# Trace of the product of two matrices, for eight batches

A Trainium2 kernel in Tile, and a series of changes to it. Each change is traced through the code, then its result is given.

For each of eight batches the kernel transposes `a` on the tensor engine into `at` through three PSUM slots and sums the elementwise product of `at` with the rows of `b` in `rows_b`. Each batch has 26 tiles: the scalar engine empties 20 of them and the vector engine 6, and the semaphores `free`, `for_scalar`, `for_vector` and `moved` pass slots and loads between engines. GpSimd issues casting loads, reusing `rows_b` first for part of `a` and then for `b`, and `product` and `for_vector` gate each reuse. In the last batch `b` arrives in ten pieces, and the tensor engine shares the work by accumulating 128-wide blocks into `trace_ps`, whose diagonal the vector engine extracts. Per-partition sums are contracted with `ones` into `total`, reduced to `result` and stored by the sync engine.

## The reference

~~~python
import numpy as np
def setup_inputs():
    B, N = 8, 2176
    return {
        "a": np.random.randn(B, N, N).astype(np.float32),
        "b": np.random.randn(B, N, N).astype(np.float32),
    }
def reference(a, b):
    prod = np.matmul(a, b)
    traces = np.diagonal(prod, axis1=1, axis2=2).sum(axis=-1)
    return traces.astype(np.float32)
import numpy as _np_drawn
_drawn = setup_inputs
def setup_inputs():
    _np_drawn.random.seed(228853995)
    return _drawn()
~~~

## The kernel

This version passes the check below.

~~~python
from contextlib import ExitStack
import concourse.bass as bass
import concourse.tile as tile
from concourse import mybir
from concourse.ordered_engine_set import OrderedEngineSet
from concourse._compat import with_exitstack
class Counted:
    def __init__(self, nc, name):
        self.sem, self.count = nc.alloc_semaphore(name), 0
    def by(self, ins, n=1):
        ins.then_inc(self.sem, n)
        self.count += n
        return self.count
@with_exitstack
def kernel_body(
    ctx: ExitStack,
    tc: tile.TileContext,
    a: bass.AP,
    b: bass.AP,
    out: bass.AP,
):
    nc = tc.nc
    P = 128
    BATCH, N, N2 = a.shape
    assert N == N2 and N % P == 0
    NT = N // P
    SIX, FIVE = 6, 5
    TWICE = 2 * SIX
    assert TWICE + FIVE == NT
    LAST = BATCH - 1
    FIRST = 2
    bf16 = mybir.dt.bfloat16
    f32 = mybir.dt.float32
    MUL, ADD = mybir.AluOpType.mult, mybir.AluOpType.add
    SLOTS = 3
    ON_TENSOR, TAKEN, CLOSE = 4, 3, 6
    SHARE = N - ON_TENSOR * P
    def sbuf(name, shape, dtype):
        return nc.alloc_sbuf_tensor(name, shape, dtype).ap()
    def psum(name, shape):
        return nc.alloc_psum_tensor(name, shape, f32).ap()
    at = sbuf("at", [P, NT, N], bf16)
    a_six = sbuf("a_six", [P, TWICE, N], bf16)
    rows_b = sbuf("rows_b", [P, NT, N], bf16)
    five, b_six = rows_b[:, 0:FIVE, :], rows_b[:, FIVE:, :]
    identity32 = sbuf("identity32", [P, P], f32)
    identity16 = sbuf("identity16", [P, P], bf16)
    ones = sbuf("ones", [P, 1], f32)
    sums = sbuf("sums", [P, TAKEN * BATCH], f32)
    late = sbuf("late", [P, 8], f32)
    ends = sbuf("ends", [P, 2], f32)
    diagonal = sbuf("diagonal", [P, P], bf16)
    result = sbuf("result", [P, BATCH], f32)
    slots = [psum(f"aT{k}", [P, 8, P]) for k in range(SLOTS)]
    trace_ps = psum("trace", [P, 4 * P])[:, 0:P]
    total = psum("total", [P, 4 * P])[0:1, 0:TAKEN * BATCH]
    groups = [(0, SIX, FIVE), (SIX * P, SIX, FIVE + SIX), (TWICE * P, FIVE, 0)]
    def tiles_of(rows, start, m):
        words = rows.bitcast(f32)
        dst = at[:, :, start:start + P * m].rearrange("q v (p r) -> q v p r", r=m)
        pairs, singles = [], []
        for first, bm, v in groups:
            if bm % 2 == 0:
                for t in range(bm // 2):
                    pairs.append((v + 2 * t, first // 2 + t, bm // 2))
            else:
                singles += [(v + r, first + r, bm) for r in range(bm)]
        for v, c0, step in pairs:
            yield (
                [(f32, r, words[:, r, c0:c0 + step * (P - 1) + 1:step]) for r in range(m)],
                dst[:, v:v + 2, :, :],
                lambda ps: ps[:, 0:m, :].bitcast(bf16).rearrange("q r (p s) -> q s p r", s=2),
            )
        each = 16 // m
        for at0 in range(0, len(singles), each):
            some = singles[at0:at0 + each]
            yield (
                [
                    (bf16, n * m + r, rows[:, r, c0:c0 + step * (P - 1) + 1:step])
                    for n, (_, c0, step) in enumerate(some) for r in range(m)
                ],
                dst[:, some[0][0]:some[0][0] + len(some), :, :],
                lambda ps, k=len(some): ps.bitcast(bf16).rearrange("q a b -> q (a b)")[
                    :, 0:k * m * P
                ].rearrange("q (n r p) -> q n p r", r=m, p=P),
            )
    six_tiles = [
        t for g in range(2)
        for t in tiles_of(a_six[:, g * SIX:(g + 1) * SIX, :], g * SIX * P, SIX)
    ]
    five_tiles = list(tiles_of(five, TWICE * P, FIVE))
    tiles = five_tiles + six_tiles
    EACH, HEAD = len(tiles), len(five_tiles)
    NECK = HEAD + len(six_tiles) // 2
    on_vector = [n for n in range(EACH) if n % 4 == 3]
    on_scalar = [n for n in range(EACH) if n not in on_vector]
    assert HEAD - 1 in on_vector and on_scalar[-1] == EACH - 1
    UPTO_HEAD = 1 + on_vector.index(HEAD - 1)
    def flat(t):
        return t.rearrange("p r k -> p (r k)")
    def six(src):
        return src[0:TWICE * P, :].rearrange("(g p r) k -> p g (r k)", g=2, r=SIX)
    def rows_of(src, start, m, r0, r1):
        return src[start:start + P * m, :].rearrange("(p r) k -> p (r k)", r=m)[:, r0 * N:r1 * N]
    by_twos = "p (g r) k -> p g (r k)"
    class Piece:
        def __init__(self, v0, v1, lo=0, hi=N):
            self.v0, self.v1, self.lo, self.hi = v0, v1, lo, hi
            start, m, base = next(g for g in groups if g[2] <= v0 < g[2] + g[1])
            r0, r1 = v0 - base, v1 - base
            assert r1 <= m and (v1 - v0 == 1 or (lo, hi) == (0, N))
            self.dst = flat(rows_b[:, v0:v1, :])[:, lo:hi + (v1 - v0 - 1) * N]
            src = b[LAST, start:start + P * m, :].rearrange("(p r) k -> p (r k)", r=m)
            self.src = src[:, r0 * N + lo:(r1 - 1) * N + hi]
    END = NT - 1
    pieces = [
        Piece(0, 5), Piece(5, 9), Piece(9, 11), Piece(11, 13), Piece(13, 14), Piece(14, 15),
        Piece(15, 16), Piece(END, NT, 6 * P, N), Piece(END, NT, 2 * P, 6 * P), Piece(END, NT, 0, 2 * P),
    ]
    whole = [piece for piece in pieces if piece.v1 < NT]
    long, middle, short = pieces[len(whole):]
    def counted(name):
        return Counted(nc, name)
    def semaphore(name):
        return nc.alloc_semaphore(name)
    d_a6, d_a5, d_b6, d_b5 = (counted(f"load_{x}") for x in ("a6", "a5", "b6", "b5"))
    d_a12, d_row = counted("load_a12"), counted("load_row")
    d_late = [counted(f"late{n}") for n in range(len(pieces))]
    zeros, ready, rounded = counted("zeros"), counted("ready"), counted("rounded")
    moved, clear = semaphore("moved"), semaphore("clear")
    for_scalar, for_vector = semaphore("for_scalar"), semaphore("for_vector")
    free = [semaphore(f"free{k}") for k in range(SLOTS)]
    uses = [len(range(k, EACH, SLOTS)) for k in range(SLOTS)]
    landed = semaphore("landed")
    scalar_done, vector_done = counted("scalar_done"), counted("vector_done")
    product, added = counted("product"), counted("added")
    parts, summed, resulted = counted("parts"), counted("summed"), counted("resulted")
    stored = counted("stored")
    gp, act, sp, dve, pe = nc.gpsimd, nc.scalar, nc.sync, nc.vector, nc.tensor
    words = flat(b_six[:, 0:2 * FIRST, :].bitcast(f32))
    def fetch(count, dst, src):
        count.by(gp.dma_start(out=dst, in_=src), 16)
    for r, issuer in enumerate((act, sp)):
        load = issuer.dma_start(
            out=words[:, r * N:(r + 1) * N], in_=rows_of(a[0], TWICE * P, FIVE, r, r + 1),
        )
        tc.no_tile_sem_insts.add(load.ins.name)
        d_row.by(load, 16)
    tc.close()
    tc.compile()
    fetch(d_a5, flat(five[:, FIRST:, :]), rows_of(a[0], TWICE * P, FIVE, FIRST, FIVE))
    fetch(d_a6, a_six.rearrange(by_twos, g=2), six(a[0]))
    for k in range(SLOTS):
        sp.sem_inc(free[k], 1 + uses[k])
    sp.sem_inc(clear)
    for n in range(BATCH):
        sp.wait_ge(d_a5.sem, 16 * (n + 1))
        if n == 0:
            sp.wait_ge(rounded.sem, 1)
        sp.sem_inc(moved)
        sp.wait_ge(d_a6.sem, 16 * (n + 1))
        sp.sem_inc(moved)
        if n == LAST:
            sp.wait_ge(d_a12.sem, 16)
        sp.sem_inc(moved)
    for k, piece in enumerate(whole):
        sp.wait_ge(d_late[k].sem, 16)
        sp.sem_inc(landed, piece.v1 - piece.v0)
    for n in range(BATCH):
        if n == 0:
            gp.wait_ge(zeros.sem, 2)
            for t in (identity32, identity16):
                ready.by(gp.affine_select(
                    out=t, in_=t, compare_op=mybir.AluOpType.not_equal, fill=1.0, base=0,
                    pattern=[[-1, P]], channel_multiplier=1,
                ))
        else:
            gp.wait_ge(product.sem, 2 * n - 1)
            fetch(d_a5, flat(five), rows_of(a[n], TWICE * P, FIVE, 0, FIVE))
            gp.wait_ge(scalar_done.sem, n)
            if n < LAST:
                fetch(d_a6, a_six.rearrange(by_twos, g=2), six(a[n]))
            else:
                for g, load in enumerate((d_a6, d_a12)):
                    fetch(
                        load, flat(a_six[:, g * SIX:(g + 1) * SIX, :]),
                        rows_of(a[n], g * SIX * P, SIX, 0, SIX),
                    )
        gp.wait_ge(for_vector, len(on_vector) * n + UPTO_HEAD)
        if n < LAST:
            fetch(d_b5, flat(five), rows_of(b[n], TWICE * P, FIVE, 0, FIVE))
            if n:
                gp.wait_ge(product.sem, 2 * n)
            fetch(d_b6, b_six.rearrange(by_twos, g=2), six(b[n]))
            continue
        for k, piece in enumerate(pieces):
            if k == 1:
                gp.wait_ge(product.sem, 2 * n)
            fetch(d_late[k], piece.dst, piece.src)
    act.wait_ge(d_row.sem, 16 * FIRST)
    rounded.by(act.copy(out=flat(five[:, 0:FIRST, :]), in_=words))
    with nc.Fori(0, BATCH, engines=OrderedEngineSet([act.engine])):
        act.wait_ge(clear, 1).then_inc(clear, -1)
        for k, t in enumerate(on_scalar):
            _, dst, view = tiles[t]
            act.wait_ge(for_scalar, 1 + k)
            ins = act.copy(out=dst, in_=view(slots[t % SLOTS]))
            ins.then_inc(free[t % SLOTS] if t != on_scalar[-1] else scalar_done.sem, 1)
        act.wait_ge(for_scalar, len(on_scalar)).then_inc(for_scalar, -len(on_scalar))
    ready.by(dve.memset(ones, 1.0))
    for t in (identity32, identity16):
        zeros.by(dve.memset(t, 0.0))
    zeros.by(dve.memset(diagonal, 0.0))
    dve.memset(sums, 0.0)
    def multiply_reduce(x, y, acc, out=None):
        return dve.tensor_tensor_reduce(
            out=x if out is None else out, in0=x, in1=y, scale=1.0, scalar=0.0,
            op0=MUL, op1=ADD, accum_out=acc,
        )
    once = nc.alloc_register(dve.engine, "once")
    dve.reg_mov(once, 1)
    with nc.Fori(
        0, dve.snap(once, min_val=1, max_val=BATCH), engines=OrderedEngineSet([dve.engine]),
        hint_back_edge=True,
    ):
        for n in range(BATCH):
            for k, t in enumerate(on_vector):
                _, dst, view = tiles[t]
                if k == 0 and n:
                    dve.wait_ge(product.sem, 2 * n).then_inc(clear, 1)
                dve.wait_ge(for_vector, len(on_vector) * n + k + 1)
                ins = dve.tensor_copy(out=dst, in_=view(slots[t % SLOTS]))
                if t != on_vector[-1]:
                    ins.then_inc(free[t % SLOTS], 1)
                else:
                    vector_done.by(ins)
            dve.wait_ge(vector_done.sem, n + 1).then_inc(free[on_vector[-1] % SLOTS], 1)
            dve.wait_ge(scalar_done.sem, n + 1).then_inc(free[on_scalar[-1] % SLOTS], 1)
            if n == LAST:
                continue
            for k, (load, t, v0) in enumerate(((d_b5, five, 0), (d_b6, b_six, FIVE))):
                dve.wait_ge(load.sem, 16 * (n + 1))
                product.by(multiply_reduce(
                    flat(at[:, v0:v0 + t.shape[1], :]), flat(t), sums[:, TAKEN * n + k:TAKEN * n + k + 1],
                ))
        taken = TAKEN * LAST
        for k, piece in enumerate(pieces):
            if piece is middle:
                continue
            if piece is whole[-1]:
                dve.wait_ge(parts.sem, k)
                parts.by(dve.reduce_sum(
                    out=sums[:, taken:taken + 1], in_=late[:, 0:k], axis=mybir.AxisListType.X,
                ))
            place = {whole[-1]: 1, long: 2}.get(piece)
            if piece is short:
                acc = ends[:, 0:1]
            else:
                acc = late[:, k:k + 1] if place is None else sums[:, taken + place:taken + place + 1]
            end = piece.hi if piece is short else N - CLOSE * P if piece is long else SHARE
            dve.wait_ge(d_late[k].sem, 16)
            x, y = (t[:, piece.v0:piece.v1, piece.lo:end] for t in (at, rows_b))
            parts.by(multiply_reduce(x, y, acc))
        dve.wait_ge(added.sem, 1)
        parts.by(multiply_reduce(identity32, trace_ps, ends[:, 1:2], out=diagonal))
        dve.wait_ge(summed.sem, 1)
        resulted.by(dve.reduce_sum(
            out=result[:1, :], in_=total.rearrange("o (b n) -> o b n", n=TAKEN),
            axis=mybir.AxisListType.X,
        ))
    alone = OrderedEngineSet([pe.engine])
    pe.wait_ge(ready.sem, 3)
    with nc.Fori(0, BATCH, engines=alone, hint_back_edge=True):
        for n, (moves, _, _) in enumerate(tiles):
            use, k = divmod(n, SLOTS)
            ps = slots[k]
            if n == 0:
                pe.wait_ge(moved, 1)
            if use:
                pe.wait_ge(free[k], 1 + use)
            else:
                pe.wait_ge(free[k], 1 + uses[k]).then_inc(free[k], -uses[k])
            if n == HEAD:
                pe.wait_ge(moved, 2)
            elif n == NECK:
                pe.wait_ge(moved, 3).then_inc(moved, -3)
            for dtype, place, src in moves:
                if dtype == f32:
                    last = pe.transpose(ps[:, place, :], src, identity32)
                else:
                    ps16 = ps.bitcast(bf16).rearrange("q a b -> q (a b)")
                    last = pe.transpose(ps16[:, place * P:(place + 1) * P], src, identity16)
            last.then_inc(for_vector if n in on_vector else for_scalar, 1)
    last = on_scalar[-1] % SLOTS
    pe.wait_ge(free[last], 1 + uses[last])
    pe.matmul(trace_ps, diagonal, diagonal, start=True, stop=False)
    x, y = flat(at), flat(rows_b)
    with nc.Fori(SHARE, SHARE + END * N, N, engines=alone) as first:
        pe.wait_ge(landed, 1).then_inc(landed, -1)
        for c in range(ON_TENSOR):
            block = bass.ds(first + c * P, P)
            pe.matmul(trace_ps, x[:, block], y[:, block], start=False, stop=False)
    for k, piece in enumerate(pieces):
        if piece in (long, middle):
            pe.wait_ge(d_late[k].sem, 16)
            for c in range(N - CLOSE * P if piece is long else piece.lo, piece.hi, P):
                block = slice(END * N + c, END * N + c + P)
                ins = pe.matmul(
                    trace_ps, x[:, block], y[:, block],
                    start=False, stop=piece is middle and c + P == piece.hi,
                )
    added.by(ins)
    pe.wait_ge(parts.sem, len(whole) + 2)
    pe.matmul(total, ones, sums, start=True, stop=False)
    pe.wait_ge(parts.sem, len(whole) + 4)
    summed.by(pe.matmul(total[:, TAKEN * LAST:TAKEN * LAST + 2], ones, ends, start=False, stop=True))
    sp.wait_ge(resulted.sem, 1)
    stored.by(sp.dma_start(
        out=out.rearrange("(a b) -> a b", a=1), in_=result[:1, :],
    ), 16)
    sp.wait_ge(stored.sem, 16)
_INS = ['a', 'b']
_OUTS = [((8,), 'float32')]
def kernel(**inputs):
    import numpy as _np
    import concourse.bacc as _bacc
    import concourse.tile as _tile
    from concourse import mybir as _mybir
    from concourse.bass_utils import run_bass_kernel_spmd as _run
    nc = _bacc.Bacc("TRN2", target_bir_lowering=False, num_devices=1)
    arrays, args = {}, []
    for name in _INS:
        a = _np.ascontiguousarray(inputs[name])
        if a.dtype.kind in "iu":
            a = a.astype(_np.int64)
        arrays[f"in_{name}_dram"] = a
        args.append(nc.dram_tensor(f"in_{name}_dram", a.shape, _mybir.dt.from_np(a.dtype), kind="ExternalInput").ap())
    for i, (shape, dtype) in enumerate(_OUTS):
        dt = _mybir.dt.from_np(_np.dtype(dtype))
        args.append(nc.dram_tensor(f"out_{i}_dram", shape, dt, kind="ExternalOutput").ap())
    with _tile.TileContext(nc) as tc:
        kernel_body(tc, *args)
    r = _run(nc, [arrays], core_ids=[0])
    got = tuple(r.results[0][f"out_{i}_dram"] for i in range(len(_OUTS)))
    return got[0]
~~~

## The check

Each version is built for the chip and then run in the instruction-level simulator with its race detector on. The run must end, and the outputs must be finite and agree with the reference within bounds. A version can fail by a data race (a PSUM bank conflict among them), a semaphore race, a deadlock, NaN or inf, wrong values, a read of memory that it has not written, or a refusal by the build. The simulator fills memory that was never written with NaN and refuses most reads of bytes that still belong to an earlier tile. Tile gives a tile its slot at its first write; tiles of one tag take their slots in the order in which the code first writes them, while other ready work may be reordered; a deadlock over slots is found when the kernel is built.

## Change 1, to the kernel above

~~~diff
--- before.py
+++ after.py
@@ -310,10 +310,8 @@
                     start=False, stop=piece is middle and c + P == piece.hi,
                 )
     added.by(ins)
-    pe.wait_ge(parts.sem, len(whole) + 2)
-    pe.matmul(total, ones, sums, start=True, stop=False)
     pe.wait_ge(parts.sem, len(whole) + 4)
-    summed.by(pe.matmul(total[:, TAKEN * LAST:TAKEN * LAST + 2], ones, ends, start=False, stop=True))
+    summed.by(pe.matmul(total, ones, sums, start=True, stop=True))
     sp.wait_ge(resulted.sem, 1)
     stored.by(sp.dma_start(
         out=out.rearrange("(a b) -> a b", a=1), in_=result[:1, :],
~~~

The change replaces the two closing matmuls into `total`, over `sums` and over `ends`, by one matmul over `sums` after the later `parts` wait. Two things are to be checked: whether every partial sum, including those held in `ends`, reaches `total`, and whether the single matmul with `start=True, stop=True` runs after the last write to `sums`.

In batch 7 the vector engine puts the `short` piece, columns 0 to 255 of row 16, in `ends[:, 0:1]`. It puts the diagonal of `trace_ps` in `ends[:, 1:2]`. That diagonal carries four blocks of each of 16 rows and ten blocks of row 16, which is 74 blocks of 128 columns; `short` adds two.

The remaining matmul reads `ones` and `sums` only. For batch 7 `sums` holds the reduction of `late` in column 21, `whole[-1]` in column 22 and `long` in column 23. That covers 208 + 5 = 213 of the 289 blocks. No line reads `ends`, so 76 blocks never reach `total`. Batches 0 to 6 keep both of their products in columns 3n and 3n+1 and stay complete.

The last write to `sums` raises `parts` to 9, and the matmul waits for 11, so its order holds, and `start=True` overwrites `total` cleanly. The sums are finite, but `result[0, 7]` lacks 76 blocks and is a wrong value.

Verdict: it gives wrong values.

Result: the version gave wrong values.

~~~text
output 0 (8,): relative error 1.237e-01 (under 2e-2 is asked for); farthest at (7,): -221.0438232421875 for -878.5940551757812
~~~

## Change 2, to the kernel above

~~~diff
--- before.py
+++ after.py
@@ -269,47 +269,54 @@
             axis=mybir.AxisListType.X,
         ))
     alone = OrderedEngineSet([pe.engine])
-    pe.wait_ge(ready.sem, 3)
-    with nc.Fori(0, BATCH, engines=alone, hint_back_edge=True):
-        for n, (moves, _, _) in enumerate(tiles):
-            use, k = divmod(n, SLOTS)
-            ps = slots[k]
-            if n == 0:
-                pe.wait_ge(moved, 1)
-            if use:
-                pe.wait_ge(free[k], 1 + use)
-            else:
-                pe.wait_ge(free[k], 1 + uses[k]).then_inc(free[k], -uses[k])
-            if n == HEAD:
-                pe.wait_ge(moved, 2)
-            elif n == NECK:
-                pe.wait_ge(moved, 3).then_inc(moved, -3)
-            for dtype, place, src in moves:
-                if dtype == f32:
-                    last = pe.transpose(ps[:, place, :], src, identity32)
+    fork = nc.cur_bb
+    pe.br("stream")
+    with nc.body("close", valid_engines=alone):
+        last = on_scalar[-1] % SLOTS
+        pe.wait_ge(free[last], 1 + uses[last])
+        pe.matmul(trace_ps, diagonal, diagonal, start=True, stop=False)
+        x, y = flat(at), flat(rows_b)
+        with nc.Fori(SHARE, SHARE + END * N, N, engines=alone) as first:
+            pe.wait_ge(landed, 1).then_inc(landed, -1)
+            for c in range(ON_TENSOR):
+                block = bass.ds(first + c * P, P)
+                pe.matmul(trace_ps, x[:, block], y[:, block], start=False, stop=False)
+        for k, piece in enumerate(pieces):
+            if piece in (long, middle):
+                pe.wait_ge(d_late[k].sem, 16)
+                for c in range(N - CLOSE * P if piece is long else piece.lo, piece.hi, P):
+                    block = slice(END * N + c, END * N + c + P)
+                    ins = pe.matmul(
+                        trace_ps, x[:, block], y[:, block],
+                        start=False, stop=piece is middle and c + P == piece.hi,
+                    )
+        added.by(ins)
+        pe.br("meet")
+    with nc.body("stream", valid_engines=alone):
+        pe.wait_ge(ready.sem, 3)
+        with nc.Fori(0, BATCH, engines=alone, hint_back_edge=True):
+            for n, (moves, _, _) in enumerate(tiles):
+                use, k = divmod(n, SLOTS)
+                ps = slots[k]
+                if n == 0:
+                    pe.wait_ge(moved, 1)
+                if use:
+                    pe.wait_ge(free[k], 1 + use)
                 else:
-                    ps16 = ps.bitcast(bf16).rearrange("q a b -> q (a b)")
-                    last = pe.transpose(ps16[:, place * P:(place + 1) * P], src, identity16)
-            last.then_inc(for_vector if n in on_vector else for_scalar, 1)
-    last = on_scalar[-1] % SLOTS
-    pe.wait_ge(free[last], 1 + uses[last])
-    pe.matmul(trace_ps, diagonal, diagonal, start=True, stop=False)
-    x, y = flat(at), flat(rows_b)
-    with nc.Fori(SHARE, SHARE + END * N, N, engines=alone) as first:
-        pe.wait_ge(landed, 1).then_inc(landed, -1)
-        for c in range(ON_TENSOR):
-            block = bass.ds(first + c * P, P)
-            pe.matmul(trace_ps, x[:, block], y[:, block], start=False, stop=False)
-    for k, piece in enumerate(pieces):
-        if piece in (long, middle):
-            pe.wait_ge(d_late[k].sem, 16)
-            for c in range(N - CLOSE * P if piece is long else piece.lo, piece.hi, P):
-                block = slice(END * N + c, END * N + c + P)
-                ins = pe.matmul(
-                    trace_ps, x[:, block], y[:, block],
-                    start=False, stop=piece is middle and c + P == piece.hi,
-                )
-    added.by(ins)
+                    pe.wait_ge(free[k], 1 + uses[k]).then_inc(free[k], -uses[k])
+                if n == HEAD:
+                    pe.wait_ge(moved, 2)
+                elif n == NECK:
+                    pe.wait_ge(moved, 3).then_inc(moved, -3)
+                for dtype, place, src in moves:
+                    if dtype == f32:
+                        last = pe.transpose(ps[:, place, :], src, identity32)
+                    else:
+                        ps16 = ps.bitcast(bf16).rearrange("q a b -> q (a b)")
+                        last = pe.transpose(ps16[:, place * P:(place + 1) * P], src, identity16)
+                last.then_inc(for_vector if n in on_vector else for_scalar, 1)
+        pe.br("close")
+    nc.switch_bb("meet", parent=fork)
     pe.wait_ge(parts.sem, len(whole) + 2)
     pe.matmul(total, ones, sums, start=True, stop=False)
     pe.wait_ge(parts.sem, len(whole) + 4)
~~~

The change puts the tensor engine's closing matmuls in a body named `close`, printed before the transposes' body `stream`, and joins them by branches to `meet`. Two things are to be checked: whether the branches run `stream`, then `close`, then `meet`, once each, and whether the instructions that all engines have after `switch_bb` are still reached with their `parts` and `resulted` waits intact.

The tensor engine leaves its first block by `pe.br("stream")`. The body `stream` waits for `ready` at 3, makes eight trips of 26 tiles and ends in `pe.br("close")`. The body `close` waits for `free[last]`, runs sixteen trips on `landed` and the ten blocks of row 16, raises `added` and ends in `pe.br("meet")`. Each body is named by one branch, and each of these branches is unconditional, so the order is `stream`, `close`, `meet`, once each. `last` is 25 % 3 = 1 when `close` is written; the transposes rebind the name only afterwards.

Both bodies carry `valid_engines=alone`, which holds only the tensor engine. The other engines' instructions printed above them were issued before `fork` was saved, and `switch_bb("meet", parent=fork)` continues from that block.

After it the tensor engine waits for `parts` at 9 and 11, and the sync engine waits for `resulted` at 1. The vector engine's eleventh `parts` needs `added`, which `close` raises before `meet` with no wait on `parts`, so no circle arises.

Verdict: it passes the check.

Result: the version passed the check.

## Change 3, to the kernel above

~~~diff
--- before.py
+++ after.py
@@ -269,47 +269,55 @@
             axis=mybir.AxisListType.X,
         ))
     alone = OrderedEngineSet([pe.engine])
-    pe.wait_ge(ready.sem, 3)
-    with nc.Fori(0, BATCH, engines=alone, hint_back_edge=True):
-        for n, (moves, _, _) in enumerate(tiles):
-            use, k = divmod(n, SLOTS)
-            ps = slots[k]
-            if n == 0:
-                pe.wait_ge(moved, 1)
-            if use:
-                pe.wait_ge(free[k], 1 + use)
-            else:
-                pe.wait_ge(free[k], 1 + uses[k]).then_inc(free[k], -uses[k])
-            if n == HEAD:
-                pe.wait_ge(moved, 2)
-            elif n == NECK:
-                pe.wait_ge(moved, 3).then_inc(moved, -3)
-            for dtype, place, src in moves:
-                if dtype == f32:
-                    last = pe.transpose(ps[:, place, :], src, identity32)
-                else:
-                    ps16 = ps.bitcast(bf16).rearrange("q a b -> q (a b)")
-                    last = pe.transpose(ps16[:, place * P:(place + 1) * P], src, identity16)
-            last.then_inc(for_vector if n in on_vector else for_scalar, 1)
-    last = on_scalar[-1] % SLOTS
-    pe.wait_ge(free[last], 1 + uses[last])
-    pe.matmul(trace_ps, diagonal, diagonal, start=True, stop=False)
-    x, y = flat(at), flat(rows_b)
-    with nc.Fori(SHARE, SHARE + END * N, N, engines=alone) as first:
-        pe.wait_ge(landed, 1).then_inc(landed, -1)
-        for c in range(ON_TENSOR):
-            block = bass.ds(first + c * P, P)
-            pe.matmul(trace_ps, x[:, block], y[:, block], start=False, stop=False)
-    for k, piece in enumerate(pieces):
-        if piece in (long, middle):
-            pe.wait_ge(d_late[k].sem, 16)
-            for c in range(N - CLOSE * P if piece is long else piece.lo, piece.hi, P):
-                block = slice(END * N + c, END * N + c + P)
-                ins = pe.matmul(
-                    trace_ps, x[:, block], y[:, block],
-                    start=False, stop=piece is middle and c + P == piece.hi,
-                )
-    added.by(ins)
+    with nc.Fori(0, 2, engines=alone) as turn:
+        fork = nc.cur_bb
+        pe.br_eq(turn, 1, on_true="close", on_false="stream")
+        with nc.body("close", valid_engines=alone):
+            last = on_scalar[-1] % SLOTS
+            pe.wait_ge(free[last], 1 + uses[last])
+            pe.matmul(trace_ps, diagonal, diagonal, start=True, stop=False)
+            x, y = flat(at), flat(rows_b)
+            with nc.Fori(SHARE, SHARE + END * N, N, engines=alone) as first:
+                pe.wait_ge(landed, 1).then_inc(landed, -1)
+                for c in range(ON_TENSOR):
+                    block = bass.ds(first + c * P, P)
+                    pe.matmul(trace_ps, x[:, block], y[:, block], start=False, stop=False)
+            for k, piece in enumerate(pieces):
+                if piece in (long, middle):
+                    pe.wait_ge(d_late[k].sem, 16)
+                    for c in range(N - CLOSE * P if piece is long else piece.lo, piece.hi, P):
+                        block = slice(END * N + c, END * N + c + P)
+                        ins = pe.matmul(
+                            trace_ps, x[:, block], y[:, block],
+                            start=False, stop=piece is middle and c + P == piece.hi,
+                        )
+            added.by(ins)
+            pe.br("meet")
+        with nc.body("stream", valid_engines=alone):
+            pe.wait_ge(ready.sem, 3)
+            with nc.Fori(0, BATCH, engines=alone, hint_back_edge=True):
+                for n, (moves, _, _) in enumerate(tiles):
+                    use, k = divmod(n, SLOTS)
+                    ps = slots[k]
+                    if n == 0:
+                        pe.wait_ge(moved, 1)
+                    if use:
+                        pe.wait_ge(free[k], 1 + use)
+                    else:
+                        pe.wait_ge(free[k], 1 + uses[k]).then_inc(free[k], -uses[k])
+                    if n == HEAD:
+                        pe.wait_ge(moved, 2)
+                    elif n == NECK:
+                        pe.wait_ge(moved, 3).then_inc(moved, -3)
+                    for dtype, place, src in moves:
+                        if dtype == f32:
+                            last = pe.transpose(ps[:, place, :], src, identity32)
+                        else:
+                            ps16 = ps.bitcast(bf16).rearrange("q a b -> q (a b)")
+                            last = pe.transpose(ps16[:, place * P:(place + 1) * P], src, identity16)
+                    last.then_inc(for_vector if n in on_vector else for_scalar, 1)
+            pe.br("meet")
+        nc.switch_bb("meet", parent=fork)
     pe.wait_ge(parts.sem, len(whole) + 2)
     pe.matmul(total, ones, sums, start=True, stop=False)
     pe.wait_ge(parts.sem, len(whole) + 4)
~~~

The change wraps the tensor engine's work in a two-turn `Fori` whose `br_eq` on `turn` selects the body `stream` or `close`, both ending at `meet`. Two things are to be checked: whether turn 0 runs only `stream` and turn 1 only `close`, with the back edge taken from `meet`, and whether `free`, `moved`, `landed` and `added` see the same waits and increments as in straight order.

`turn` takes the values 0 and 1, and `br_eq(turn, 1, on_true="close", on_false="stream")` tests it. On turn 0 the false side runs `stream`; on turn 1 the true side runs `close`. Each body ends in `pe.br("meet")`, so neither falls into the other. `nc.switch_bb("meet", parent=fork)` stands inside the outer `with`, so the loop closes from `meet`, and the two `parts` waits are outside it and run once.

`stream` lowers `free` by 9, 9 and 8 in each of its eight trips, and the evacuations restore the same numbers. It takes 3 from `moved` per trip against the sync engine's three raises per batch. `close` then waits for `free[1]` at 10, reached when the vector engine has seen the eighth `scalar_done`.

`landed` receives 5+4+2+2+1+1+1 = 16 and is lowered sixteen times in `close`. Raises that come during turn 0 stay counted. `added.by(ins)` is written once and lies only on turn 1's path, so the vector engine's wait at 1 follows the finished blocks.

Verdict: it passes the check.

Result: the version passed the check.

## Change 4, on top of change 3

This one passes the check and is taken as given; some later changes start from it.

~~~diff
--- before.py
+++ after.py
@@ -33,7 +33,7 @@
     f32 = mybir.dt.float32
     MUL, ADD = mybir.AluOpType.mult, mybir.AluOpType.add
     SLOTS = 3
-    ON_TENSOR, TAKEN, CLOSE = 4, 3, 6
+    ON_TENSOR, TAKEN, CLOSE = 4, 5, 6
     SHARE = N - ON_TENSOR * P
     def sbuf(name, shape, dtype):
         return nc.alloc_sbuf_tensor(name, shape, dtype).ap()
@@ -48,7 +48,6 @@
     ones = sbuf("ones", [P, 1], f32)
     sums = sbuf("sums", [P, TAKEN * BATCH], f32)
     late = sbuf("late", [P, 8], f32)
-    ends = sbuf("ends", [P, 2], f32)
     diagonal = sbuf("diagonal", [P, P], bf16)
     result = sbuf("result", [P, BATCH], f32)
     slots = [psum(f"aT{k}", [P, 8, P]) for k in range(SLOTS)]
@@ -124,6 +123,8 @@
     def semaphore(name):
         return nc.alloc_semaphore(name)
     d_a6, d_a5, d_b6, d_b5 = (counted(f"load_{x}") for x in ("a6", "a5", "b6", "b5"))
+    mark = sbuf("mark", [P, 16 * 120], bf16)
+    d_mark = counted("load_mark")
     d_a12, d_row = counted("load_a12"), counted("load_row")
     d_late = [counted(f"late{n}") for n in range(len(pieces))]
     zeros, ready, rounded = counted("zeros"), counted("ready"), counted("rounded")
@@ -192,6 +193,9 @@
             if n:
                 gp.wait_ge(product.sem, 2 * n)
             fetch(d_b6, b_six.rearrange(by_twos, g=2), six(b[n]))
+            if n == 0:
+                for k in range(1, 16):
+                    fetch(d_mark, mark[0:k, 8 * k * (k - 1):8 * k * (k + 1)], b[n, 0:k, 0:16 * k])
             continue
         for k, piece in enumerate(pieces):
             if k == 1:
@@ -252,17 +256,14 @@
                 parts.by(dve.reduce_sum(
                     out=sums[:, taken:taken + 1], in_=late[:, 0:k], axis=mybir.AxisListType.X,
                 ))
-            place = {whole[-1]: 1, long: 2}.get(piece)
-            if piece is short:
-                acc = ends[:, 0:1]
-            else:
-                acc = late[:, k:k + 1] if place is None else sums[:, taken + place:taken + place + 1]
+            place = {whole[-1]: 1, long: 2, short: 3}.get(piece)
+            acc = late[:, k:k + 1] if place is None else sums[:, taken + place:taken + place + 1]
             end = piece.hi if piece is short else N - CLOSE * P if piece is long else SHARE
             dve.wait_ge(d_late[k].sem, 16)
             x, y = (t[:, piece.v0:piece.v1, piece.lo:end] for t in (at, rows_b))
             parts.by(multiply_reduce(x, y, acc))
         dve.wait_ge(added.sem, 1)
-        parts.by(multiply_reduce(identity32, trace_ps, ends[:, 1:2], out=diagonal))
+        parts.by(multiply_reduce(identity32, trace_ps, sums[:, taken + 4:], out=diagonal))
         dve.wait_ge(summed.sem, 1)
         resulted.by(dve.reduce_sum(
             out=result[:1, :], in_=total.rearrange("o (b n) -> o b n", n=TAKEN),
@@ -318,10 +319,8 @@
                     last.then_inc(for_vector if n in on_vector else for_scalar, 1)
             pe.br("meet")
         nc.switch_bb("meet", parent=fork)
-    pe.wait_ge(parts.sem, len(whole) + 2)
-    pe.matmul(total, ones, sums, start=True, stop=False)
     pe.wait_ge(parts.sem, len(whole) + 4)
-    summed.by(pe.matmul(total[:, TAKEN * LAST:TAKEN * LAST + 2], ones, ends, start=False, stop=True))
+    summed.by(pe.matmul(total, ones, sums, start=True, stop=True))
     sp.wait_ge(resulted.sem, 1)
     stored.by(sp.dma_start(
         out=out.rearrange("(a b) -> a b", a=1), in_=result[:1, :],
~~~

## Change 5, on top of change 2

~~~diff
--- before.py
+++ after.py
@@ -163,6 +163,8 @@
         if n == LAST:
             sp.wait_ge(d_a12.sem, 16)
         sp.sem_inc(moved)
+    last = on_scalar[-1] % SLOTS
+    sp.wait_ge(free[last], 1 + uses[last])
     for k, piece in enumerate(whole):
         sp.wait_ge(d_late[k].sem, 16)
         sp.sem_inc(landed, piece.v1 - piece.v0)
~~~

The change makes the sync engine wait for `free[last]` to reach `1 + uses[last]` before it starts raising `landed`. Two things are to be checked: whether that wait on `free[last]` is ordered against the tensor engine's `then_inc(free[k], -uses[k])`, and whether the increments of `landed` still arrive without a cycle among the sync, vector and tensor engines.

`last` is 25 % 3 = 1 and `uses[1]` is 9, so the sync engine waits for `free[1]` at 10. The sync engine itself set that semaphore to 10 at the start. In each of eight trips the tensor engine lowers it by 9 at tile 1, and nine evacuations bring it back. It therefore stands at 10 between batch 6 and batch 7.

Before the new wait, the sync engine's waits for batch 7 are on `d_a5`, `d_a6` and `d_a12`. GpSimd issues those loads behind `product` and `scalar_done` of earlier batches. The first raise of `moved` lets the tensor engine begin batch 7, but nothing reports the decrement at tile 1 back to the sync engine. The wait can pass on batch 6's 10 before that decrement, or meet 1 after it: a semaphore race on `free[1]`.

Batch 7's evacuations need no `landed`, so there is no cycle. After the last decrement the count returns to 10 and stays, and each raise of `landed` keeps its own `d_late` wait, so a chip would not be harmed; the check's rule is broken.

Verdict: it fails with a semaphore race.

Result: the version failed with a semaphore race.

~~~text
SemaphoreRace: SP (I-135) waits for semaphore $124 free1 >= 10 but is not ordered after PE (I-533) (decremented it to 1), which can make it false again: on hardware the wait may pass before that, after it, or never.
~~~

## Change 6, on top of change 3

~~~diff
--- before.py
+++ after.py
@@ -33,7 +33,7 @@
     f32 = mybir.dt.float32
     MUL, ADD = mybir.AluOpType.mult, mybir.AluOpType.add
     SLOTS = 3
-    ON_TENSOR, TAKEN, CLOSE = 4, 3, 6
+    ON_TENSOR, CLOSE = 4, 6
     SHARE = N - ON_TENSOR * P
     def sbuf(name, shape, dtype):
         return nc.alloc_sbuf_tensor(name, shape, dtype).ap()
@@ -46,14 +46,14 @@
     identity32 = sbuf("identity32", [P, P], f32)
     identity16 = sbuf("identity16", [P, P], bf16)
     ones = sbuf("ones", [P, 1], f32)
-    sums = sbuf("sums", [P, TAKEN * BATCH], f32)
+    sums = sbuf("sums", [P, 2, BATCH], f32)
+    columns = sbuf("columns", [P, BATCH + 2], f32)
     late = sbuf("late", [P, 8], f32)
-    ends = sbuf("ends", [P, 2], f32)
     diagonal = sbuf("diagonal", [P, P], bf16)
     result = sbuf("result", [P, BATCH], f32)
     slots = [psum(f"aT{k}", [P, 8, P]) for k in range(SLOTS)]
     trace_ps = psum("trace", [P, 4 * P])[:, 0:P]
-    total = psum("total", [P, 4 * P])[0:1, 0:TAKEN * BATCH]
+    total = psum("total", [P, 4 * P])[0:1, 0:BATCH]
     groups = [(0, SIX, FIVE), (SIX * P, SIX, FIVE + SIX), (TWICE * P, FIVE, 0)]
     def tiles_of(rows, start, m):
         words = rows.bitcast(f32)
@@ -135,6 +135,7 @@
     scalar_done, vector_done = counted("scalar_done"), counted("vector_done")
     product, added = counted("product"), counted("added")
     parts, summed, resulted = counted("parts"), counted("summed"), counted("resulted")
+    joined = counted("joined")
     stored = counted("stored")
     gp, act, sp, dve, pe = nc.gpsimd, nc.scalar, nc.sync, nc.vector, nc.tensor
     words = flat(b_six[:, 0:2 * FIRST, :].bitcast(f32))
@@ -197,6 +198,16 @@
             if k == 1:
                 gp.wait_ge(product.sem, 2 * n)
             fetch(d_late[k], piece.dst, piece.src)
+    upto = len(whole)
+    gp.wait_ge(parts.sem, upto + 1)
+    joined.by(gp.tensor_tensor(
+        out=sums[:, 0, LAST:], in0=late[:, upto - 1:upto], in1=late[:, upto:upto + 1], op=ADD,
+    ))
+    gp.wait_ge(joined.sem, 1)
+    gp.wait_ge(parts.sem, upto + 2)
+    joined.by(gp.tensor_tensor(
+        out=columns[:, 0:BATCH], in0=sums[:, 0, :], in1=sums[:, 1, :], op=ADD,
+    ))
     act.wait_ge(d_row.sem, 16 * FIRST)
     rounded.by(act.copy(out=flat(five[:, 0:FIRST, :]), in_=words))
     with nc.Fori(0, BATCH, engines=OrderedEngineSet([act.engine])):
@@ -241,34 +252,30 @@
             for k, (load, t, v0) in enumerate(((d_b5, five, 0), (d_b6, b_six, FIVE))):
                 dve.wait_ge(load.sem, 16 * (n + 1))
                 product.by(multiply_reduce(
-                    flat(at[:, v0:v0 + t.shape[1], :]), flat(t), sums[:, TAKEN * n + k:TAKEN * n + k + 1],
+                    flat(at[:, v0:v0 + t.shape[1], :]), flat(t), sums[:, k, n:n + 1],
                 ))
-        taken = TAKEN * LAST
         for k, piece in enumerate(pieces):
             if piece is middle:
                 continue
             if piece is whole[-1]:
                 dve.wait_ge(parts.sem, k)
                 parts.by(dve.reduce_sum(
-                    out=sums[:, taken:taken + 1], in_=late[:, 0:k], axis=mybir.AxisListType.X,
+                    out=late[:, k + 1:k + 2], in_=late[:, 0:k], axis=mybir.AxisListType.X,
                 ))
-            place = {whole[-1]: 1, long: 2}.get(piece)
-            if piece is short:
-                acc = ends[:, 0:1]
+            if piece in whole:
+                acc = late[:, k:k + 1]
             else:
-                acc = late[:, k:k + 1] if place is None else sums[:, taken + place:taken + place + 1]
+                acc = sums[:, 1, LAST:] if piece is long else columns[:, BATCH:BATCH + 1]
             end = piece.hi if piece is short else N - CLOSE * P if piece is long else SHARE
             dve.wait_ge(d_late[k].sem, 16)
             x, y = (t[:, piece.v0:piece.v1, piece.lo:end] for t in (at, rows_b))
             parts.by(multiply_reduce(x, y, acc))
         dve.wait_ge(added.sem, 1)
-        parts.by(multiply_reduce(identity32, trace_ps, ends[:, 1:2], out=diagonal))
+        parts.by(multiply_reduce(identity32, trace_ps, columns[:, BATCH + 1:], out=diagonal))
         dve.wait_ge(summed.sem, 1)
-        resulted.by(dve.reduce_sum(
-            out=result[:1, :], in_=total.rearrange("o (b n) -> o b n", n=TAKEN),
-            axis=mybir.AxisListType.X,
-        ))
+        resulted.by(dve.tensor_copy(out=result[:1, :], in_=total))
     alone = OrderedEngineSet([pe.engine])
+    MOSTLY = 12
     with nc.Fori(0, 2, engines=alone) as turn:
         fork = nc.cur_bb
         pe.br_eq(turn, 1, on_true="close", on_false="stream")
@@ -282,16 +289,7 @@
                 for c in range(ON_TENSOR):
                     block = bass.ds(first + c * P, P)
                     pe.matmul(trace_ps, x[:, block], y[:, block], start=False, stop=False)
-            for k, piece in enumerate(pieces):
-                if piece in (long, middle):
-                    pe.wait_ge(d_late[k].sem, 16)
-                    for c in range(N - CLOSE * P if piece is long else piece.lo, piece.hi, P):
-                        block = slice(END * N + c, END * N + c + P)
-                        ins = pe.matmul(
-                            trace_ps, x[:, block], y[:, block],
-                            start=False, stop=piece is middle and c + P == piece.hi,
-                        )
-            added.by(ins)
+            pe.wait_ge(d_late[len(whole)].sem, MOSTLY)
             pe.br("meet")
         with nc.body("stream", valid_engines=alone):
             pe.wait_ge(ready.sem, 3)
@@ -318,10 +316,24 @@
                     last.then_inc(for_vector if n in on_vector else for_scalar, 1)
             pe.br("meet")
         nc.switch_bb("meet", parent=fork)
-    pe.wait_ge(parts.sem, len(whole) + 2)
-    pe.matmul(total, ones, sums, start=True, stop=False)
-    pe.wait_ge(parts.sem, len(whole) + 4)
-    summed.by(pe.matmul(total[:, TAKEN * LAST:TAKEN * LAST + 2], ones, ends, start=False, stop=True))
+    for k, piece in enumerate(pieces):
+        if piece in (long, middle):
+            pe.wait_ge(d_late[k].sem, 16)
+            for c in range(N - CLOSE * P if piece is long else piece.lo, piece.hi, P):
+                block = slice(END * N + c, END * N + c + P)
+                ins = pe.matmul(
+                    trace_ps, x[:, block], y[:, block],
+                    start=False, stop=piece is middle and c + P == piece.hi,
+                )
+    added.by(ins)
+    pe.wait_ge(joined.sem, 2)
+    pe.matmul(total, ones, columns[:, 0:BATCH], start=True, stop=False)
+    for k in range(2):
+        pe.wait_ge(parts.sem, len(whole) + 3 + k)
+        ins = pe.matmul(
+            total[:, LAST:], ones, columns[:, BATCH + k:BATCH + k + 1], start=False, stop=k == 1,
+        )
+    summed.by(ins)
     sp.wait_ge(resulted.sem, 1)
     stored.by(sp.dma_start(
         out=out.rearrange("(a b) -> a b", a=1), in_=result[:1, :],
~~~

The change joins partial sums on GpSimd into `columns`, contracts them by three matmuls into `total`, and moves the last row's matmuls past `meet`, behind an added wait at `MOSTLY`. Two things are to be checked: whether every read of the `long` piece follows `d_late[len(whole)]` at 16, and whether `parts` and `joined` order each addition after its operands and before its readers.

One `fetch` raises `d_late[7]`, by 16; index 7 is `long`, since `len(whole)` is 7. The vector engine waits for 16 before its product, and the tensor engine waits for 16 after `meet` before its blocks from column 1408 on, so every read follows 16. `close`, however, now ends with `pe.wait_ge(d_late[len(whole)].sem, MOSTLY)`, and `MOSTLY` is 12.

The Trainium skill's page "DMA: Bandwidth & Descriptors" states that the engines of one DMA add to its semaphore separately as they finish, so a value below 16 does not tell which bytes have landed. The wait at 12 can be met part-way through this load, and the check treats that as a semaphore race. No data is read between it and the wait at 16, so a chip would not be harmed.

The additions are ordered. `parts` is 8 after `whole[-1]`, where GpSimd adds two `late` columns, and 9 after `long`. The second addition also waits for `joined` at 1, and the matmul for 2. The wait at 12 alone decides.

Verdict: it fails with a semaphore race.

Result: the version failed with a semaphore race.

~~~text
SemaphoreRace: PE (I-516) waits for semaphore $113 late7 >= 12, which can be met part-way through Pool (I-219) (incremented it to 16): on hardware the wait may pass before all of it has landed.
~~~

## Change 7, on top of change 4

~~~diff
--- before.py
+++ after.py
@@ -123,8 +123,6 @@
     def semaphore(name):
         return nc.alloc_semaphore(name)
     d_a6, d_a5, d_b6, d_b5 = (counted(f"load_{x}") for x in ("a6", "a5", "b6", "b5"))
-    mark = sbuf("mark", [P, 16 * 120], bf16)
-    d_mark = counted("load_mark")
     d_a12, d_row = counted("load_a12"), counted("load_row")
     d_late = [counted(f"late{n}") for n in range(len(pieces))]
     zeros, ready, rounded = counted("zeros"), counted("ready"), counted("rounded")
@@ -136,7 +134,8 @@
     scalar_done, vector_done = counted("scalar_done"), counted("vector_done")
     product, added = counted("product"), counted("added")
     parts, summed, resulted = counted("parts"), counted("summed"), counted("resulted")
-    stored = counted("stored")
+    stored, near = counted("stored"), counted("near")
+    SPAN = 11 * P
     gp, act, sp, dve, pe = nc.gpsimd, nc.scalar, nc.sync, nc.vector, nc.tensor
     words = flat(b_six[:, 0:2 * FIRST, :].bitcast(f32))
     def fetch(count, dst, src):
@@ -193,9 +192,6 @@
             if n:
                 gp.wait_ge(product.sem, 2 * n)
             fetch(d_b6, b_six.rearrange(by_twos, g=2), six(b[n]))
-            if n == 0:
-                for k in range(1, 16):
-                    fetch(d_mark, mark[0:k, 8 * k * (k - 1):8 * k * (k + 1)], b[n, 0:k, 0:16 * k])
             continue
         for k, piece in enumerate(pieces):
             if k == 1:
@@ -211,6 +207,8 @@
             ins = act.copy(out=dst, in_=view(slots[t % SLOTS]))
             ins.then_inc(free[t % SLOTS] if t != on_scalar[-1] else scalar_done.sem, 1)
         act.wait_ge(for_scalar, len(on_scalar)).then_inc(for_scalar, -len(on_scalar))
+    act.wait_ge(d_late[len(whole) - 1].sem, 16)
+    near.by(act.copy(out=a_six[:, 1, 0:SPAN], in_=a_six[:, 0, 0:SPAN]))
     ready.by(dve.memset(ones, 1.0))
     for t in (identity32, identity16):
         zeros.by(dve.memset(t, 0.0))
@@ -270,6 +268,7 @@
             axis=mybir.AxisListType.X,
         ))
     alone = OrderedEngineSet([pe.engine])
+    MOSTLY = 12
     with nc.Fori(0, 2, engines=alone) as turn:
         fork = nc.cur_bb
         pe.br_eq(turn, 1, on_true="close", on_false="stream")
@@ -283,16 +282,7 @@
                 for c in range(ON_TENSOR):
                     block = bass.ds(first + c * P, P)
                     pe.matmul(trace_ps, x[:, block], y[:, block], start=False, stop=False)
-            for k, piece in enumerate(pieces):
-                if piece in (long, middle):
-                    pe.wait_ge(d_late[k].sem, 16)
-                    for c in range(N - CLOSE * P if piece is long else piece.lo, piece.hi, P):
-                        block = slice(END * N + c, END * N + c + P)
-                        ins = pe.matmul(
-                            trace_ps, x[:, block], y[:, block],
-                            start=False, stop=piece is middle and c + P == piece.hi,
-                        )
-            added.by(ins)
+            pe.wait_ge(near.sem, 1)
             pe.br("meet")
         with nc.body("stream", valid_engines=alone):
             pe.wait_ge(ready.sem, 3)
@@ -319,6 +309,16 @@
                     last.then_inc(for_vector if n in on_vector else for_scalar, 1)
             pe.br("meet")
         nc.switch_bb("meet", parent=fork)
+    for k, piece in enumerate(pieces):
+        if piece in (long, middle):
+            pe.wait_ge(d_late[k].sem, 16)
+            for c in range(N - CLOSE * P if piece is long else piece.lo, piece.hi, P):
+                block = slice(END * N + c, END * N + c + P)
+                ins = pe.matmul(
+                    trace_ps, x[:, block], y[:, block],
+                    start=False, stop=piece is middle and c + P == piece.hi,
+                )
+    added.by(ins)
     pe.wait_ge(parts.sem, len(whole) + 4)
     summed.by(pe.matmul(total, ones, sums, start=True, stop=True))
     sp.wait_ge(resulted.sem, 1)
~~~

The change drops `mark`, adds a scalar-engine copy within `a_six` that raises `near`, and moves the last row's matmuls past `meet`, with `close` ending on a wait for `near`. Two things are to be checked: whether `near` can be raised without progress beyond that wait, and whether the copy in `a_six` is ordered after the loads and transposes that use those rows.

`near` is raised by the scalar engine after its eight trips and after `d_late[6]` at 16. The trips need eight raises of `clear`, one from the sync engine and seven from the vector engine, and tiles from `stream`, which finishes on turn 0. The load behind `d_late[6]` follows `for_vector` at 44 and `product` at 14, both reached without `close`. So the tensor engine's wait for `near` on turn 1 is met by engines that do not wait for it.

The last trip of the scalar loop takes `for_scalar` at 20, which includes tile 25, the final transposed tile. Transposes complete in program order, so all reads of `a_six` are over, and they had followed `d_a6` at 128 and `d_a12` at 16. No later load or read uses these rows, so the copy stands alone.

After `meet`, the `long` and `middle` blocks follow their own waits at 16, and the last one raises `added`. The vector engine then extracts the diagonal as the eleventh `parts`, and the matmul over `sums` waits for 11.

Verdict: it passes the check.

Result: the version passed the check.

## Change 8, on top of change 4

~~~diff
--- before.py
+++ after.py
@@ -123,8 +123,6 @@
     def semaphore(name):
         return nc.alloc_semaphore(name)
     d_a6, d_a5, d_b6, d_b5 = (counted(f"load_{x}") for x in ("a6", "a5", "b6", "b5"))
-    mark = sbuf("mark", [P, 16 * 120], bf16)
-    d_mark = counted("load_mark")
     d_a12, d_row = counted("load_a12"), counted("load_row")
     d_late = [counted(f"late{n}") for n in range(len(pieces))]
     zeros, ready, rounded = counted("zeros"), counted("ready"), counted("rounded")
@@ -193,9 +191,6 @@
             if n:
                 gp.wait_ge(product.sem, 2 * n)
             fetch(d_b6, b_six.rearrange(by_twos, g=2), six(b[n]))
-            if n == 0:
-                for k in range(1, 16):
-                    fetch(d_mark, mark[0:k, 8 * k * (k - 1):8 * k * (k + 1)], b[n, 0:k, 0:16 * k])
             continue
         for k, piece in enumerate(pieces):
             if k == 1:
@@ -270,6 +265,7 @@
             axis=mybir.AxisListType.X,
         ))
     alone = OrderedEngineSet([pe.engine])
+    MOSTLY = 12
     with nc.Fori(0, 2, engines=alone) as turn:
         fork = nc.cur_bb
         pe.br_eq(turn, 1, on_true="close", on_false="stream")
@@ -283,16 +279,7 @@
                 for c in range(ON_TENSOR):
                     block = bass.ds(first + c * P, P)
                     pe.matmul(trace_ps, x[:, block], y[:, block], start=False, stop=False)
-            for k, piece in enumerate(pieces):
-                if piece in (long, middle):
-                    pe.wait_ge(d_late[k].sem, 16)
-                    for c in range(N - CLOSE * P if piece is long else piece.lo, piece.hi, P):
-                        block = slice(END * N + c, END * N + c + P)
-                        ins = pe.matmul(
-                            trace_ps, x[:, block], y[:, block],
-                            start=False, stop=piece is middle and c + P == piece.hi,
-                        )
-            added.by(ins)
+            pe.wait_ge(d_late[len(whole)].sem, MOSTLY)
             pe.br("meet")
         with nc.body("stream", valid_engines=alone):
             pe.wait_ge(ready.sem, 3)
@@ -319,6 +306,16 @@
                     last.then_inc(for_vector if n in on_vector else for_scalar, 1)
             pe.br("meet")
         nc.switch_bb("meet", parent=fork)
+    for k, piece in enumerate(pieces):
+        if piece in (long, middle):
+            pe.wait_ge(d_late[k].sem, 16)
+            for c in range(N - CLOSE * P if piece is long else piece.lo, piece.hi, P):
+                block = slice(END * N + c, END * N + c + P)
+                ins = pe.matmul(
+                    trace_ps, x[:, block], y[:, block],
+                    start=False, stop=piece is middle and c + P == piece.hi,
+                )
+    added.by(ins)
     pe.wait_ge(parts.sem, len(whole) + 4)
     summed.by(pe.matmul(total, ones, sums, start=True, stop=True))
     sp.wait_ge(resulted.sem, 1)
~~~

The change drops `mark`, moves the last row's matmuls past `meet`, and ends `close` with a wait for `d_late[len(whole)]` at `MOSTLY`, which is 12. Two things are to be checked: whether a wait at 12 on a semaphore raised by one load's 16 is accepted and satisfiable, and whether every matmul reading the `long` and `middle` pieces follows its own wait at 16.

`d_late[len(whole)]` is `d_late[7]`, the semaphore of the `long` piece. Exactly one GpSimd `fetch` raises it, by 16. The new wait at the end of `close` asks for `MOSTLY`, which is 12. That load depends on `for_vector` at 44 and `product` at 14, which `stream` and the vector engine reach without `close`, so the value does arrive and no circle forms.

The 16 is made of separate additions, one per DMA engine as its share lands. A count of 12 is a point inside this one load and says nothing about which of its bytes are present. The tensor engine can pass `pe.wait_ge(d_late[len(whole)].sem, MOSTLY)` part-way through the load, and the check calls that a semaphore race.

After `meet`, the six `long` blocks follow `d_late[7]` at 16, and the four `middle` blocks follow `d_late[8]` at 16. No matmul relies on 12, so a chip would compute the same sums; the rule against a partial threshold is what breaks.

Verdict: it fails with a semaphore race.

Result: the version failed with a semaphore race.

~~~text
SemaphoreRace: PE (I-511) waits for semaphore $113 late7 >= 12, which can be met part-way through Pool (I-219) (incremented it to 16): on hardware the wait may pass before all of it has landed.
~~~
